# A change to a kernel

A Trainium2 kernel in raw Bass for eight cores. Each change is traced through the code before it is run; then its result is given, and at the end why.

## The inputs

From the reference program:

~~~python
D_MODEL = 1024
BATCH = 8
SEQ = 2048
DEPTH = 2
DEC_BATCH = 128
DEC_SEQ = 4
PAST_LEN = 16384
PAGE_SIZE = 128
HEAD_DIM = 64
W_A = 3 * D_MODEL // 8
W_B = 3 * D_MODEL // 8
W_C = D_MODEL // 4
A_HEADS = W_A // HEAD_DIM
B_HEADS = W_B // HEAD_DIM
C_HEADS = W_C // HEAD_DIM
MIX_WIDTH = W_A + W_B + W_C
A_KERNEL = 31
B_KERNEL = 3
CHUNK = 128
EPS = 1e-6
SPLIT_SIZES = (W_A, W_A, W_A, W_B, W_B, W_B, W_B, W_C, W_C, W_C)
IN_WIDTH = sum(SPLIT_SIZES)
kernel_name = "hybrid_conformer_shortconv_chunkmlp_step"
def setup_inputs(seed: int = 0) -> dict:
    key = jax.random.key(seed)
    ks = jax.random.split(key, 20)
    f32 = jnp.float32
    nrm = lambda k, s: jax.random.normal(k, s, f32)
    return {
        "x_prompt": nrm(ks[0], (BATCH, SEQ, D_MODEL)),
        "x_sample": nrm(ks[1], (DEC_BATCH, DEC_SEQ, D_MODEL)),
        "state_a_conv": 0.5 * nrm(ks[2], (DEPTH, DEC_BATCH, A_KERNEL - 1, W_A)),
        "state_b_conv": 0.5 * nrm(ks[3], (DEPTH, DEC_BATCH, B_KERNEL - 1, W_B)),
        "norm_g": 1.0 + 0.05 * nrm(ks[4], (DEPTH, D_MODEL)),
        "w_in": nrm(ks[5], (DEPTH, D_MODEL, IN_WIDTH)) * D_MODEL ** -0.5,
        "a_conv_w": nrm(ks[6], (DEPTH, A_KERNEL, W_A)) * A_KERNEL ** -0.5,
        "a_conv_b": 0.02 * nrm(ks[7], (DEPTH, W_A)),
        "a_ln_g": 1.0 + 0.05 * nrm(ks[8], (DEPTH, W_A)),
        "a_ln_b": 0.02 * nrm(ks[9], (DEPTH, W_A)),
        "b_conv_w": nrm(ks[10], (DEPTH, B_KERNEL, W_B)) * B_KERNEL ** -0.5,
        "c_ln_g": 1.0 + 0.05 * nrm(ks[11], (DEPTH, W_C)),
        "c_ln_b": 0.02 * nrm(ks[12], (DEPTH, W_C)),
        "c_ws": nrm(ks[13], (DEPTH, C_HEADS, CHUNK, CHUNK)) * CHUNK ** -0.5,
        "c_bs": 1.0 + 0.1 * nrm(ks[14], (DEPTH, C_HEADS, CHUNK)),
        "w_out": nrm(ks[15], (DEPTH, MIX_WIDTH, D_MODEL)) * MIX_WIDTH ** -0.5,
        "final_g": 1.0 + 0.05 * nrm(ks[16], (D_MODEL,)),
    }
~~~

## The kernel

This version passes the check below. Parts that the changes do not touch are left out, as marked.

~~~python
import numpy as np
from contextlib import ExitStack
import concourse.bass as bass
import concourse.mybir as mybir
from concourse.bass_utils import run_bass_kernel_spmd
F32 = mybir.dt.float32
BF16 = mybir.dt.bfloat16
AF = mybir.ActivationFunctionType
ALU = mybir.AluOpType
NCORES = 8
D = 1024
INW = 3456
NCT = INW // 128
WA = 384
WC = 256
DEPTH = 2
SEQ = 2048
NSEG = 16
DSEQ = 4
NS = NSEG * DSEQ
KA = 31
KB = 3
NB = 512
NBLK = SEQ // NB
NT = NB // 128
EPS = 1e-6
CT_AV, CT_AG, CT_AZ = 0, 3, 6
CT_BH, CT_BB, CT_BC, CT_BZ = 9, 12, 15, 18
CT_CU, CT_CV, CT_CZ = 21, 23, 25
GROUPS = [(CT_AV, 3), (CT_AG, 3), (CT_CV, 2), (CT_BH, 3), (CT_BC, 3), (CT_BB, 3), (CT_BZ, 3), (CT_CU, 2),
          (CT_CZ, 2), (CT_AZ, 3)]
STAGED = GROUPS[:5]
AW = NB + 32
SW = 36
SFLAT = NSEG * SW
A4W = SFLAT
SBLK = (2, 1)
PH = (False, False)
HX = (KA - 1) // 2
EW = AW // 2
class Op:
    __slots__ = ("eng", "fn", "deps", "multi", "dma", "idx", "sig", "prewait")
    def __init__(self, eng, fn, multi, dma, idx):
        self.eng, self.fn, self.multi, self.dma, self.idx = eng, fn, multi, dma, idx
        self.deps = set()
        self.sig = None
        self.prewait = None
class Sched:
    COMPUTE = ("pe", "act", "dve", "pool")
    MAXV = 4000
    NDMA = {"sp": 40, "pool": 24, "act": 8}
    def __init__(self):
        self.ops = []
        self.lastw = {}
        self.rd = {}
    def add(self, eng, fn, reads=(), writes=(), multi=False, dma=False):
        op = Op(eng, fn, multi, dma, len(self.ops))
        psr = [k for k in reads if isinstance(k, tuple) and k[0] == "psb"]
        if psr:
            reads = [k for k in reads if not (isinstance(k, tuple) and k[0] == "psb")]
            writes = list(writes) + psr
        for k in reads:
            w = self.lastw.get(k)
            if w is not None:
                op.deps.add(w)
        for k in writes:
            w = self.lastw.get(k)
            if w is not None:
                op.deps.add(w)
            op.deps.update(self.rd.get(k, ()))
        for k in reads:
            self.rd.setdefault(k, []).append(op.idx)
        for k in writes:
            self.lastw[k] = op.idx
            self.rd[k] = []
        op.deps.discard(op.idx)
        self.ops.append(op)
        return op
    def emit(self, nc, stack, block):
# ... lines 80 to 101 left out
        def getsem(name):
            if name not in sems:
                sems[name] = stack.enter_context(nc.semaphore(name))
            return sems[name]
# ... lines 106 to 166 left out
def build_program():
    nc = bass.Bass("TRN2", target_bir_lowering=False)
    S = Sched()
    def din(name, shape):
        return nc.dram_tensor(name, shape, F32, kind="ExternalInput").ap()
    def dout(name, shape):
        return nc.dram_tensor(name, shape, F32, kind="ExternalOutput").ap()
# ... lines 174 to 177 left out
    st_bt = din("st_bt", [DEPTH, 128, 3 * NSEG * 2])
    gn = din("gn", [DEPTH + 1, D])
    gc = din("gc", [128, 8])
    w_in = din("w_in", [DEPTH, NCT, 128, 1024])
# ... lines 182 to 195 left out
    sa_n = dout("sa_n", [DEPTH, 128, 3 * NS])
    sb_n = dout("sb_n", [DEPTH, 128, 3 * NSEG * 2])
    sv_s = dout("sv_s", [DEPTH, NS, WC])
    w1s = nc.dram_tensor("w1s", [NCT, 128, 1024], BF16).ap()
    xs = nc.dram_tensor("xs", [SEQ, D], F32).ap()
    hs = nc.dram_tensor("hs", [SEQ + NS, D], BF16).ap()
    ad4 = nc.dram_tensor("ad4", [2, 32, 12, AW], BF16).ap()
    ad4s = nc.dram_tensor("ad4s", [32, 12, SFLAT], BF16).ap()
    adx = nc.dram_tensor("adx", [2, 3, 2, 128, EW], BF16).ap()
    ads = nc.dram_tensor("ads", [3, 2, 128, SFLAT // 2], BF16).ap()
    cbd = nc.dram_tensor("cbd", [2, 3, 2, 128, NB // 2], F32).ap()
    csd = nc.dram_tensor("csd", [3, 2, 128, NS // 2], F32).ap()
    lns = nc.dram_tensor("lns", [2, 2, NT, 128], F32).ap()
    stack = ExitStack()
    with stack:
        def sb(name, shape, dt=F32):
            return stack.enter_context(nc.sbuf_tensor(name, shape, dt))
# ... lines 213 to 216 left out
        h_tm = sb("h_tm", [128, NH, D], BF16)
        h_fm = [sb("h_fm%d" % i, [128, 8, NB], BF16) for i in range(2)]
        h_fs = sb("h_fs", [128, 8, NS], BF16)
        mix = sb("mix", [128, 8, NB], BF16)
        mix_s = sb("mix_s", [128, 8, NS], BF16)
        A4 = sb("A4", [128, 12, A4W], BF16)
        A4f = A4[:].rearrange("p g t -> p (g t)")
        A4p = A4f[:, 0:12 * AW].rearrange("p (g t) -> p g t", t=AW)
        A8 = A4f[:, 0:24 * EW].rearrange("p (g t) -> p g t", t=EW)
        A8s = A4f.rearrange("p (g t) -> p g t", g=24)
        W4 = sb("W4", [128, 12, 8, 32], BF16)
        W8 = W4[:].rearrange("p b m c -> p (b m c)").rearrange("p (g s c) -> p g s c", g=24, s=4)
        a_ext = sb("a_ext", [128, 3, AW], BF16)
        aph = a_ext[:].rearrange("p c (f x) -> p c f x", f=2)
        a_s = sb("a_s", [128, 3 * SFLAT], BF16)
        asph = a_s[:].rearrange("p (f n) -> p f n", f=2)
        z_ext = sb("z_ext", [128, 3, NB + 2], BF16)
        z_s = sb("z_s", [128, 3 * NSEG * 6], BF16)
        t1 = sb("t1", [128, N1, NB])
        bb = sb("bb", [128, 3, NB])
        tC = sb("tC", [128, 2, NB])
        cb = sb("cb", [128, 3, NB])
        cbh = sb("cbh", [128, 3, NB], BF16)
        sq = sb("sq", [128, 3, NB], BF16)
        mvb = sb("mvb", [128, 2, NB])
        lnr = sb("lnr", [128, 2, 128])
        vn_bf = sb("vn_bf", [128, NT, WC], BF16)
        g_a = sb("g_a", [128, D])
        g_b = sb("g_b", [128, D])
        id_bf = sb("id_bf", [128, 128], BF16)
# ... lines 247 to 282 left out
        NBANK = 8
        pb = [stack.enter_context(nc.psum_tensor("pb%d" % i, [128, 512], F32)) for i in range(NBANK)]
        ring = {"bank": 0, "x": 0, "h": 0, "t": 0, "c": 0}
        span = {"bank": NBANK}
        SB = NBANK - 1
        def turn(name, n):
            v = ring[name]
            ring[name] = (v + 1) % n
            return v
        def bank():
            v = ring["bank"] % span["bank"]
            ring["bank"] = v + 1
            return v
        def pk(b):
            return ("psb", b)
        def act(out, in_, fn, reads, writes, **kw):
            S.add("act", lambda e: e.activation(out=out, in_=in_, func=fn, **kw), reads=reads, writes=writes)
        def tt(out, a, b, op, reads, writes, eng="dve"):
            S.add(eng, lambda e: e.tensor_tensor(out=out, in0=a, in1=b, op=op), reads=reads, writes=writes)
        def ts(out, a, s1, s2, op0, op1, reads, writes, eng="dve"):
            if op1 is None:
                S.add(eng, lambda e: e.tensor_scalar(out, a, s1, None, op0), reads=reads, writes=writes)
            else:
                S.add(eng, lambda e: e.tensor_scalar(out, a, s1, s2, op0, op1), reads=reads, writes=writes)
        def stt(out, a, s, b, op0, op1, reads, writes):
            S.add("dve", lambda e: e.scalar_tensor_tensor(out=out, in0=a, scalar=s, in1=b, op0=op0, op1=op1),
                  reads=reads, writes=writes)
        def dma(q, out, in_, reads, writes):
            S.add(q, lambda e: e.dma_start(out=out, in_=in_), reads=reads, writes=writes, dma=True)
        def mm(out, lhsT, rhs, start, stop, reads, writes, **kw):
            S.add("pe", lambda e: e.matmul(out, lhsT, rhs, start=start, stop=stop, **kw), reads=reads, writes=writes)
        def v4(ap):
            return ap.rearrange("p (g i) -> p g i", i=DSEQ)
        def load_win(l, c0, n):
            staged = l == 1 and (c0, n) in STAGED
            src = (w1s if staged else w_in[l])[c0:c0 + n].rearrange("c p e -> p c e")
            dma("pool", w_in_sb[:, c0:c0 + n].rearrange("p c k e -> p c (k e)"), src,
                [("w1s", c) for c in range(c0, c0 + n)] if staged else [], [("win", c) for c in range(c0, c0 + n)])
        def load_wout(l, hf, after=()):
            dma("pool", w_out_sb[:, :, hf * 512:(hf + 1) * 512], w_out[l][:, :, hf * 512:(hf + 1) * 512], list(after),
                [("wout", hf)])
        def prestage(i, after):
            c0, n = STAGED[i]
            dma("pool", w1s[c0:c0 + n].rearrange("c p e -> p c e"), w_in[1, c0:c0 + n].rearrange("c p e -> p c e"),
                after, [("w1s", c) for c in range(c0, c0 + n)])
        def x_load(src, rows, q, reads=()):
            i = turn("x", NX)
            dma(q, xr[0:rows, i, :], src, list(reads), [("xr", i)])
            return i
# ... lines 332 to 342 left out
        def h_scale(i, rows, c, g, gk):
            ht = turn("h", NH)
            stt(h_tm[0:rows, ht, :], xr[0:rows, i, :], rs[0:rows, c:c + 1], g[0:rows, :], ALU.mult, ALU.mult,
                [("xr", i), ("rs", c), gk], [("htm", ht)])
            return ht
        def h_first(i, rows):
            return h_scale(i, rows, rms(i, rows), g_a, "g_a")
        def h_turn(ht, rows=128):
            bk = bank()
            view = pb[bk][:].bitcast(BF16).rearrange("p (k t) -> p k t", t=128)
            for k in range(8):
                S.add("pe", lambda e, k=k: e.transpose(view[:, k, 0:rows], h_tm[0:rows, ht, k * 128:(k + 1) * 128],
                                                       id_bf[0:rows, 0:rows]),
                      reads=[("htm", ht), "id_bf"], writes=[pk(bk)])
            return bk, view
        def h_out(turned, par, j, split):
            bk, view = turned
            dst = h_fm[par][:, :, j * 128:(j + 1) * 128]
            if not split:
                act(dst, view, AF.Copy, [pk(bk)], [("hfm", par, j), ("hfm", par, j, 1)])
                return
            act(dst[:, 0:4], view[:, 0:4], AF.Copy, [pk(bk)], [("hfm", par, j)])
            S.add("dve", lambda e: e.tensor_copy(dst[:, 4:8], view[:, 4:8]), reads=[pk(bk)], writes=[("hfm", par, j, 1)])
        def h_load(b):
            S.add("sp", lambda e: e.dma_start_transpose(out=h_fm[b % 2][:, :, :], in_=hs[b * NB:(b + 1) * NB, :]),
                  reads=[("hs", b * NT + j) for j in range(NT)], writes=hkeys(b), dma=True)
        def h_load_s():
            S.add("sp", lambda e: e.dma_start_transpose(out=h_fs[:, :, :], in_=hs[SEQ:SEQ + NS, :]),
                  reads=[("hs", 16)], writes=["hfs"], dma=True)
        def hkeys(b):
            return [("hfm", b % 2, j) for j in range(NT)] + [("hfm", b % 2, j, 1) for j in range(NT)]
        def proj(ct, b):
            bk = bank()
            for k in range(8):
                mm(pb[bk][:, :], w_in_sb[:, ct, k, :], h_fm[b % 2][:, k, :], k == 0, k == 7,
                   [("win", ct)] + hkeys(b), [pk(bk)])
            return bk
        def proj_s(ct, bk, off):
            for k in range(8):
                mm(pb[bk][:, off:off + NS], w_in_sb[:, ct, k, :], h_fs[:, k, :], k == 0, k == 7,
                   [("win", ct), "hfs"], [pk(bk)])
        def fill_a4(b):
            d = ad4[b % 2]
            for q in range(4):
                dma("sp", d.rearrange("k (c q) t -> q k c t", q=4)[q], a_ext[32 * q:32 * q + 32, :, :],
                    [("aext", c) for c in range(3)], [("ad4", b % 2, q)])
            n = 12 * AW - 3
            for j in range(4):
                dma("sp", A4f[32 * j:32 * j + 32, 0:n], d.rearrange("k g t -> k (g t)")[:, j:j + n],
                    [("ad4", b % 2, q) for q in range(4)], [("a4", q, j) for q in range(4)])
        def fq(ap):
            return ap.rearrange("p (q f) -> p f q", f=2)
        def store_a8(c, b):
            dma("sp", adx[b % 2, c].rearrange("f p x -> p f x"), aph[:, c], [("aext", c)], [("adx", b % 2, c)])
        def load_a8(src, w, keys):
            n = 8 * w - 3
            for f in range(2):
                sv = src[:, f].rearrange("c (k g) x -> k c (g x)", g=8)
                for i in range(4):
                    dst = A4f[64 * f + 16 * i:64 * f + 16 * i + 16, 0:24 * w].rearrange("p (c n) -> p c n", c=3)
                    dma("sp", dst[:, :, 0:n], sv[:, :, i:i + n], keys(f), [("a8", f, i)])
        def fill_a8(b):
            load_a8(adx[b % 2], EW, lambda f: [("adx", b % 2, c) for c in range(3)])
        def fill_a8_s():
            for f in range(2):
                dma("sp", ads[:, f].rearrange("c p n -> p c n"), asph[:, f].rearrange("p (c n) -> p c n", c=3),
                    ["as"], [("ads", f)])
            load_a8(ads, SFLAT // 2, lambda f: [("ads", f)])
        def copy_a4(i):
            q, j = divmod(i, 4)
            av = A4p.rearrange("p (c q) t -> p c q t", q=4)
            n = NB + 28
            dst, src = av[32 * j:32 * j + 32, :, q, 0:n], a_ext[32 * q:32 * q + 32, :, j:j + n]
            keys = [("aext", c) for c in range(3)]
            if i % 3:
                act(dst, src, AF.Copy, keys, [("a4", q, j)])
            else:
                S.add("dve", lambda e: e.tensor_copy(dst, src), reads=keys, writes=[("a4", q, j)])
        def fill_a4_s():
            for q in range(4):
                dma("sp", ad4s.rearrange("k (c q) t -> q k c t", q=4)[q],
                    a_s[32 * q:32 * q + 32, :].rearrange("p (c t) -> p c t", c=3), ["as"], [("ad4s", q)])
            n = 12 * SFLAT - 3
            for j in range(4):
                dma("sp", A4f[32 * j:32 * j + 32, 0:n], ad4s.rearrange("k g t -> k (g t)")[:, j:j + n],
                    [("ad4s", q) for q in range(4)], [("a4", q, j) for q in range(4)])
        def glu(c, l, bv, bg):
            t = turn("t", N1)
            act(t1[:, t, :], pb[bg][:, :], AF.Tanh, [pk(bg)], [("t1", t)], scale=0.5)
            if PH[l]:
                stt(aph[:, c, :, HX:HX + NB // 2], fq(t1[:, t, :]), 1.0, fq(pb[bv][:, :]), ALU.add, ALU.mult,
                    [("t1", t), pk(bv)], [("aext", c)])
                return t
            stt(a_ext[:, c, KA - 1:KA - 1 + NB], t1[:, t, :], 1.0, pb[bv][:, :], ALU.add, ALU.mult,
                [("t1", t), pk(bv)], [("aext", c)])
            return t
        def avg(l, b, smp, hook):
            sbk = SB
            for c in range(3):
                bv = proj(CT_AV + c, b)
                if smp:
                    proj_s(CT_AV + c, sbk, c * NS)
                bg = proj(CT_AG + c, b)
                if smp:
                    proj_s(CT_AG + c, sbk, 192 + c * NS)
                t = glu(c, l, bv, bg)
                if PH[l]:
                    store_a8(c, b)
                if b == NBLK - 1:
                    stt(a32p[:, c, :], t1[:, t, NB - KA + 1:NB], 1.0, pb[bv][:, NB - KA + 1:NB], ALU.add, ALU.mult,
                        [("t1", t), pk(bv)], ["a32p"])
                hook(c)
            if PH[l]:
                fill_a8(b)
            else:
                fill_a4(b)
            if b == NBLK - 1:
                ts(a32p[:], a32p[:], 0.5, None, ALU.mult, None, ["a32p"], ["a32p"])
                dma("sp", sa_p[l], a32p[:].rearrange("p c k -> p (c k)"), ["a32p"], [("sa_p", l)])
            if smp:
                act(th_s[:], pb[sbk][:, 192:384], AF.Tanh, [pk(sbk)], ["th_s"], scale=0.5)
                if PH[l]:
                    for f in range(2):
                        stt(asph[:, f].rearrange("p (g x) -> p g x", x=SW // 2)[:, :, HX:HX + 2], v4(th_s[:])[:, :, f::2], 1.0,
                            v4(pb[sbk][:, 0:192])[:, :, f::2], ALU.add, ALU.mult, ["th_s", pk(sbk)], ["as"])
                else:
                    asg = a_s[:].rearrange("p (g r) -> p g r", r=SW)[:, :, KA - 1:KA - 1 + DSEQ]
                    stt(asg, v4(th_s[:]), 1.0, v4(pb[sbk][:, 0:192]), ALU.add, ALU.mult, ["th_s", pk(sbk)], ["as"])
                stt(cb_s[:], th_s[:], 1.0, pb[sbk][:, 0:192], ALU.add, ALU.mult, ["th_s", pk(sbk)], ["cb_s"])
                ts(cb_s[:], cb_s[:], 0.5, None, ALU.mult, None, ["cb_s"], ["cb_s"])
                dma("sp", sa_n[l], cb_s[:], ["cb_s"], [("sa_n", l)])
        def cv(l, b, smp):
            bks = [bank(), bank()]
            wv = [w_in_sb[:, CT_CV:CT_CV + 2, k, :] for k in range(8)]
            wk = [("win", CT_CV), ("win", CT_CV + 1)]
            for j in range(NT):
                bk, off = bks[j // 2], (j % 2) * WC
# ... lines 480 to 484 left out
                S.add("dve", lambda e, bk=bk, off=off, j=j: e.bn_stats(st6[:, j, :], pb[bk][:, off:off + WC]),
                      reads=[pk(bk)], writes=[("st6", j)])
                S.add("dve", lambda e, j=j: e.bn_aggr(mv[:, j, :], st6[:, j, :]), reads=[("st6", j)], writes=["mv"])
            ts(rsc[:], mv[:, :, 1], 1.0, EPS, ALU.mult, ALU.add, ["mv"], ["rsc"], eng="pool")
            tt(rsc[:], rsc[:], nhalf[:, 0:NT], ALU.pow, ["rsc", "nhalf"], ["rsc"], eng="pool")
            if smp:
                sbk = bank()
                for k in range(8):
                    mm(pb[sbk][0:NS, 0:WC].rearrange("p (a e) -> p a e", a=2), h_fs[:, k, :], wv[k], k == 0, k == 7,
                       wk + ["hfs"], [pk(sbk)])
                S.add("dve", lambda e: e.bn_stats(st6_s[:], pb[sbk][0:NS, 0:WC]), reads=[pk(sbk)], writes=["st6_s"])
                S.add("dve", lambda e: e.bn_aggr(mv_s[:], st6_s[:]), reads=["st6_s"], writes=["mv_s"])
                ts(rsc_s[:], mv_s[:, 1:2], 1.0, EPS, ALU.mult, ALU.add, ["mv_s"], ["rsc_s"], eng="pool")
# ... lines 498 to 511 left out
                tt(ncv_s[:], ncv_s[:], tC[0:64, 0, WC:2 * WC], ALU.add, ["ncv_s", ("tC", 0)], ["ncv_s"])
                dma("sp", sv_s[l], ncv_s[:], ["ncv_s"], [("sv_s", l)])
        def bhc(l, b, smp, norm, hook):
            sbk = SB
            for c in range(3):
                bh_ = proj(CT_BH + c, b)
                if smp:
                    proj_s(CT_BH + c, sbk, c * NS)
                bc_ = proj(CT_BC + c, b)
                if smp:
                    proj_s(CT_BC + c, sbk, 192 + c * NS)
                t = turn("t", N1)
                act(t1[:, t, :], pb[bh_][:, :], AF.Copy, [pk(bh_)], [("t1", t)])
                if c == 0:
                    norm()
                else:
                    zconv(l, c - 1)
                hook(c)
                tt(z_ext[:, c, 2:2 + NB], pb[bc_][:, :], t1[:, t, :], ALU.mult, [("t1", t), pk(bc_)], [("zext", c)])
                if b == NBLK - 1:
                    tt(z32p[:, c, :], pb[bc_][:, NB - 2:NB], t1[:, t, NB - 2:NB], ALU.mult, [("t1", t), pk(bc_)], ["z32p"])
            if b == NBLK - 1:
                dma("sp", sb_p[l], z32p[:].rearrange("p c k -> p (c k)"), ["z32p"], [("sb_p", l)])
            if smp:
                act(th_s[:], pb[sbk][:, 0:192], AF.Copy, [pk(sbk)], ["th_s"])
                zg = z_s[:].rearrange("p (g r) -> p g r", r=6)[:, :, 2:6]
                tt(zg, v4(pb[sbk][:, 192:384]), v4(th_s[:]), ALU.mult, ["th_s", pk(sbk)], ["zs"])
                tt(tC_s[:, 0:96].rearrange("p (g i) -> p g i", i=2), v4(pb[sbk][:, 192:384])[:, :, 2:4], v4(th_s[:])[:, :, 2:4],
                   ALU.mult, ["th_s", pk(sbk)], ["tC_s"])
                dma("sp", sb_n[l], tC_s[:, 0:96], ["tC_s"], [("sb_n", l)])
        def zconv(l, c):
            ts(bb[:, c, :], z_ext[:, c, 0:NB], colsA[:, l, c, 3:4], None, ALU.mult, None, [("zext", c), "colsA"],
               [("bb", c)])
            for k in (1, 2):
                stt(bb[:, c, :], z_ext[:, c, k:k + NB], colsA[:, l, c, 3 + k:4 + k], bb[:, c, :], ALU.mult, ALU.add,
                    [("zext", c), "colsA", ("bb", c)], [("bb", c)])
        def zconv_end(l, smp):
            S.add("dve", lambda e: e.tensor_copy(z_ext[:, :, 0:2], z_ext[:, :, NB:NB + 2]),
                  reads=[("zext", c) for c in range(3)], writes=[("zext", c) for c in range(3)])
            if smp:
                zv = z_s[:].rearrange("p (c g r) -> p c g r", c=3, r=6)
                bv = bb_s[:].rearrange("p (c g i) -> p c g i", c=3, i=DSEQ)
# ... lines 554 to 620 left out
        def shift_a(l):
            if PH[l]:
                av = a_ext[:].rearrange("p c (f x) -> p (c f) x", f=2)
                S.add("dve", lambda e: e.tensor_copy(av[:, :, 0:HX], av[:, :, NB // 2:NB // 2 + HX]),
                      reads=[("aext", c) for c in range(3)], writes=[("aext", c) for c in range(3)])
                return
            S.add("dve", lambda e: e.tensor_copy(a_ext[:, :, 0:KA - 1], a_ext[:, :, NB:NB + KA - 1]),
                  reads=[("aext", c) for c in range(3)], writes=[("aext", c) for c in range(3)])
        def bbz(l, b, c):
            b1, b2 = proj(CT_BB + c, b), proj(CT_BZ + c, b)
            return b1, b2
        def bbz_ew(c, b1, b2):
            t = turn("t", N1)
            act(t1[:, t, :], pb[b2][:, :], AF.Silu, [pk(b2)], [("t1", t)])
            tt(bb[:, c, :], pb[b1][:, :], bb[:, c, :], ALU.mult, [pk(b1), ("bb", c)], [("bb", c)])
            tt(mix[:, 3 + c, :], bb[:, c, :], t1[:, t, :], ALU.mult, [("bb", c), ("t1", t)], [("mix", 3 + c)])
        def bbz_s():
            sbk = SB
            for c in range(3):
                proj_s(CT_BB + c, sbk, c * NS)
                proj_s(CT_BZ + c, sbk, 192 + c * NS)
            act(th_s[:], pb[sbk][:, 192:384], AF.Silu, [pk(sbk)], ["th_s"])
            tt(bb_s[:], pb[sbk][:, 0:192], bb_s[:], ALU.mult, [pk(sbk), "bb_s"], ["bb_s"])
            tt(mix_s[:, 3:6, :].rearrange("p c t -> p (c t)"), bb_s[:], th_s[:], ALU.mult, ["bb_s", "th_s"], ["mixB_s"])
        def ln_rows(bk):
            for o, src, nm in ((0, cbh, "cbh"), (128, sq, "sq")):
                for c in range(3):
                    for j in range(NT):
                        mm(pb[bk][32 * j:32 * j + 32, o:o + 128], ones_bf[:, 0:32], src[:, c, j * 128:(j + 1) * 128],
                           c == 0, c == 2, ["ones_bf", (nm, c)], [pk(bk)], tile_position=(0, 32 * j))
# ... lines 651 to 658 left out
        def ln_mean(psm, psq, mean, var, bk, km, kv):
            act(mean, psm, AF.Copy, [pk(bk)], [km], scale=1.0 / WA)
            tt(var, mean, mean, ALU.mult, [km], [kv])
            stt(var, psq, 1.0 / WA, var, ALU.mult, ALU.subtract, [pk(bk), kv], [kv])
        def ln_rstd(var, kv):
            act(var, var, AF.Sqrt, [kv, "eps"], [kv], bias=eps_col[:, :], scale=1.0)
            S.add("dve", lambda e: e.reciprocal(var, var), reads=[kv], writes=[kv])
        def ln_spread(l, b):
            if PH[l]:
                dst = lns[b % 2].rearrange("a j t -> a (j t)").rearrange("a (f j t) -> f j a t", f=2, j=4)
                for f in range(2):
                    dma("sp", dst[f], lnr[16 * f:128:32, :, 0:64], ["lnm", "lnv"], [("lns", b % 2, f)])
            else:
                src = lnr[0:128:32]
                dma("sp", lns[b % 2].rearrange("a j t -> j a t"), src, ["lnm", "lnv"], [("lns", b % 2, f) for f in range(2)])
            dma("sp", mvb[:].rearrange("p a t -> p (a t)"), bass.AP(lns.tensor, (b % 2) * 2 * NB, [[0, 128], [1, 2 * NB]]),
                [("lns", b % 2, f) for f in range(2)], ["mvb"])
        def ln_apply(l, c):
            tt(cb[:, c, :], cb[:, c, :], mvb[:, 0, :], ALU.subtract, [("cb", c), "mvb"], [("cb", c)])
            tt(cb[:, c, :], cb[:, c, :], mvb[:, 1, :], ALU.mult, [("cb", c), "mvb"], [("cb", c)])
            act(cb[:, c, :], cb[:, c, :], AF.Silu, [("cb", c), "colsA"], [("cb", c)], bias=colsA[:, l, c, 2:3],
                scale=colsA[:, l, c, 1:2])
        def cuz(l, b, hc):
            b0 = bank()
            for j in range(NT):
                for hh in range(2):
                    h = 2 * hc + hh
                    mm(pb[b0][64 * hh:64 * hh + 64, j * 128:(j + 1) * 128], vn_bf[:, j, h * 64:(h + 1) * 64], wmT[:, h, :],
                       True, True, [("vn", j), "wmT"], [pk(b0)])
            b1, b2 = proj(CT_CU + hc, b), proj(CT_CZ + hc, b)
            tv = tC[:, hc, :].rearrange("p (j t) -> p j t", t=128)
            stt(tv, pb[b0][:, :].rearrange("p (j t) -> p j t", t=128), colsC[:, l, hc, 0:1],
                cbias[:, l, hc, :].unsqueeze(1).broadcast_to([128, NT, 128]), ALU.mult, ALU.add,
                [pk(b0), "colsC", ("cbias", l)], [("tC", hc)])
            tt(tC[:, hc, :], pb[b1][:, :], tC[:, hc, :], ALU.mult, [pk(b1), ("tC", hc)], [("tC", hc)])
            t = turn("t", N1)
            act(t1[:, t, :], pb[b2][:, :], AF.Silu, [pk(b2)], [("t1", t)])
            tt(mix[:, 6 + hc, :], tC[:, hc, :], t1[:, t, :], ALU.mult, [("tC", hc), ("t1", t)], [("mix", 6 + hc)])
        def cuz_s(l):
            sbk = SB
            for h in range(4):
                hc, hh = h // 2, h % 2
                mm(pb[sbk][64 * hh:64 * hh + 64, hc * NS:(hc + 1) * NS], vn_s[:, h * 64:(h + 1) * 64], wblk[:, h, :],
                   True, True, ["vn_s", "wblk"], [pk(sbk)])
            for hc in range(2):
                proj_s(CT_CU + hc, sbk, 128 + hc * NS)
                proj_s(CT_CZ + hc, sbk, 256 + hc * NS)
            for hc in range(2):
                stt(v4(tC_s[:, hc * NS:(hc + 1) * NS]), v4(pb[sbk][:, hc * NS:(hc + 1) * NS]), colsC[:, l, hc, 0:1],
                    cbias[:, l, hc, 0:DSEQ].unsqueeze(1).broadcast_to([128, NSEG, DSEQ]), ALU.mult, ALU.add,
                    [pk(sbk), "colsC", ("cbias", l)], ["tC_s"])
            tt(tC_s[:], pb[sbk][:, 128:256], tC_s[:], ALU.mult, [pk(sbk), "tC_s"], ["tC_s"])
            act(th_s[:, 0:128], pb[sbk][:, 256:384], AF.Silu, [pk(sbk)], ["th_s"])
            tt(mix_s[:, 6:8, :].rearrange("p c t -> p (c t)"), tC_s[:], th_s[:, 0:128], ALU.mult, ["tC_s", "th_s"],
               ["mixC_s"])
        def az(b, c):
            return proj(CT_AZ + c, b)
        def az_ew(l, c, bk):
# ... lines 717 to 723 left out
        def az_s():
            sbk = SB
            for c in range(3):
                proj_s(CT_AZ + c, sbk, c * NS)
            act(th_s[:], pb[sbk][:, 0:192], AF.Silu, [pk(sbk)], ["th_s"])
# ... lines 729 to 756 left out
        KORD = [3, 4, 5, 6, 7, 0, 1, 2]
        def o_mm(bk, hf, rows, lhs, keys, ks, start, stop):
            for k in ks:
                mm(pb[bk][0:rows, :], lhs(k), w_out_sb[:, k, hf * 512:(hf + 1) * 512], start and k == ks[0],
                   stop and k == ks[-1], keys(k) + [("wout", hf)], [pk(bk)])
        def o_add(bk, hf, rows, i):
            sl = slice(hf * 512, (hf + 1) * 512)
            tt(xr[0:rows, i, sl], pb[bk][0:rows, :], xr[0:rows, i, sl], ALU.add, [pk(bk), ("xr", i)], [("xr", i)])
        def o_tile(i, rows, lhs, keys):
            for hf in range(2):
                bk = bank()
                o_mm(bk, hf, rows, lhs, keys, KORD, True, True)
                o_add(bk, hf, rows, i)
# ... lines 770 to 783 left out
        def o_load(l, slot):
            if l == 0:
                return x_load(x_p[slot * 128:slot * 128 + 128, :], 128, "pool")
            return x_load(xs[slot * 128:slot * 128 + 128, :], 128, "pool", [("xs", slot)])
        def mix_p(j):
            return (lambda k: mix[:, k, j * 128:(j + 1) * 128]), (lambda k: [("mix", k)])
        def mix_smp():
            return (lambda k: mix_s[:, k, :]), (lambda k: ["mixB_s" if 3 <= k < 6 else ("mixC_s" if k >= 6 else "mixA_s")])
        def o_stage(l, b, ox, hooks, smp):
            done = None
            for j in range(NT):
                o_tile(ox[j], 128, *mix_p(j))
                fin = o_norm(l, b * NT + j, ox[j], 128)
                if j in hooks:
                    hooks[j]()
                if done:
                    done()
                done = fin
            if smp:
                o_tile(NX, NS, *mix_smp())
                done()
                done = o_norm(l, 16, NX, NS)
            done()
        def o_tail(l, b, ox):
            bks = [[bank(), bank()] for _ in range(2)]
            for ks, first, fin in ((KORD[0:5], True, False), (KORD[5:8], False, True)):
# ... lines 810 to 852 left out
        def build_w8(l, c, eng="dve"):
            S.add(eng, lambda e: e.tensor_tensor(
                out=W8[:, 8 * c:8 * c + 8].rearrange("p g s (k f) -> p (g s) k f", f=2),
                in0=id16[:].unsqueeze(1).unsqueeze(3).broadcast_to([128, 32, 16, 2]),
                in1=wcol[:, 64 * c:64 * c + 64].rearrange("p (n f) -> p n f", f=2).unsqueeze(2).broadcast_to([128, 32, 16, 2]),
                op=ALU.mult),
                reads=["wcol", "id16"], writes=[("w4", c)])
        def build_masks():
            tt(id16[:], id32[:, 0:16], id32[:, 16:32], ALU.add, ["id32"], ["id16"], eng="pool")
            tt(pm2[:, 0:8], id16[:, 0:8], id16[:, 8:16], ALU.add, ["id16"], ["pm2"], eng="pool")
            tt(pm2[:, 8:12], pm2[:, 0:4], pm2[:, 4:8], ALU.add, ["pm2"], ["pm2"], eng="pool")
            tt(pm2[:, 12:14], pm2[:, 8:10], pm2[:, 10:12], ALU.add, ["pm2"], ["pm2"], eng="pool")
            for dst, n, key in ((pm, 16, "pm"), (pms, 128, "pms")):
                ts(dst[:], pm2[:, 12:14].unsqueeze(2).broadcast_to([128, 2, n]), 2.0, None, ALU.mult, None, ["pm2"], [key],
                   eng="pool")
        def build_w(l, c, eng="dve"):
            if PH[l]:
                build_w8(l, c, eng)
            else:
                build_w4(l, c, eng)
        def load_wcol(l):
            if PH[l]:
                dma("sp", wcol[:], wc8[l], [], ["wcol"])
            else:
                dma("sp", wcol[:, 0:96], wc4[l], [], ["wcol"])
        def build_w4(l, c, eng="dve"):
            S.add(eng, lambda e: e.tensor_tensor(
                out=W4[:, 4 * c:4 * c + 4].rearrange("p b m c -> p (b m) c"),
                in0=id32[:].unsqueeze(1).broadcast_to([128, 32, 32]),
                in1=wcol[:, 32 * c:32 * c + 32].unsqueeze(2).broadcast_to([128, 32, 32]), op=ALU.mult),
                reads=["wcol", "id32"], writes=[("w4", c)])
        def load_mix(l):
            dma("sp", tC[:, 0, :], wst[l], [], [("tC", 0)])
            dma("sp", tC[0:64, 1, 0:256], wss[l], [], [("tC", 1)])
        def build_mix(l):
            tt(wmT[:], tC[:, 0, :].rearrange("p (h t) -> p h t", h=4), maskT[:].unsqueeze(1).broadcast_to([128, 4, 128]),
               ALU.mult, [("tC", 0), "maskT"], ["wmT"])
            tt(wblk[:], tC[0:64, 1, 0:256].rearrange("p (h t) -> p h t", h=4),
               maskT[0:64, 0:64].unsqueeze(1).broadcast_to([64, 4, 64]), ALU.mult, [("tC", 1), "maskT"], ["wblk"])
        def build_cbias(l):
            bk = bank()
            mm(pb[bk][:, :], ones_bf[:], wmT[:].rearrange("p h t -> p (h t)"), True, True, ["ones_bf", "wmT"], [pk(bk)])
            for h in range(4):
                hc, p0 = h // 2, 64 * (h % 2)
                stt(cbias[p0:p0 + 64, l, hc, :], pb[bk][p0:p0 + 64, h * 128:(h + 1) * 128], colsC[p0:p0 + 64, l, hc, 1:2],
                    cbias[p0:p0 + 64, l, hc, :], ALU.mult, ALU.add, [pk(bk), "colsC", ("cbias", l)], [("cbias", l)])
        def load_hist(l):
            cbk = [("cb", c) for c in range(3)]
            dma("sp", cb[:].rearrange("p c t -> p (c t)")[:, 0:3 * 480], st_at[l].rearrange("p c k -> p (c k)"), [], cbk)
            dma("sp", bb_s[:, 0:96], st_bt[l], [], ["bb_s"])
            dma("sp", tC[0:64, 0, :], bass.AP(cgb.tensor, l * 2 * WC, [[0, 64], [1, 2 * WC]]),
                [], [("tC", 0)])
            dma("sp", sa_o[l], st_a[l, :, DSEQ:KA - 1, :], [], [("sa_o", l)])
        def put_hist(l):
# ... lines 907 to 914 left out
            S.add("dve", lambda e: e.tensor_copy(z_s[:].rearrange("p (g r) -> p g r", r=6)[:, :, 0:2],
                                                 bb_s[:, 0:96].rearrange("p (g r) -> p g r", r=2)),
                  reads=["bb_s"], writes=["zs"])
        def g_row(dst, i, key):
            dma("sp", dst[:], bass.AP(gn.tensor, i * D, [[0, 128], [1, D]]), [], [key])
        for t_, v_, k_ in ((nhalf, -0.5, ["nhalf"]), (eps_col, EPS, ["eps"]), (id_bf, 0.0, ["id_bf"]),
# ... lines 921 to 935 left out
        def h_zero(j):
            ht = turn("h", NH)
            i, c = hx[j], cs[j]
            ts(h_tm[:, ht, :], xr[:, i, :], rs[:, c:c + 1], None, ALU.mult, None, [("xr", i), ("rs", c)], [("htm", ht)])
            bk, view = h_turn(ht)
            return bk, view
        def h_zero_out(j, turned):
            bk, view = turned
            tt(h_fm[0][:, :, j * 128:(j + 1) * 128], view, gcol[:].unsqueeze(2).broadcast_to([128, 8, 128]), ALU.mult,
               [pk(bk), "gcol"], [("hfm", 0, j), ("hfm", 0, j, 1)])
        def half(ct, bk, hf):
            for k in range(8):
                mm(pb[bk][:, hf * 256:(hf + 1) * 256], w_in_sb[:, ct, k, :], h_fm[0][:, k, hf * 256:(hf + 1) * 256],
                   k == 0, k == 7, [("win", ct), ("hfm", 0, 2 * hf), ("hfm", 0, 2 * hf + 1)], [pk(bk)])
        def first_avg():
            gb = {}
            def halves(c, hf):
                if hf == 0:
                    gb[c] = (bank(), bank())
                half(CT_AV + c, gb[c][0], hf)
                half(CT_AG + c, gb[c][1], hf)
# ... lines 957 to 966 left out
            glu(0, 0, *gb[0])
            if PH[0]:
                store_a8(0, 0)
            halves(1, 1)
            glu(1, 0, *gb[1])
            if PH[0]:
                store_a8(1, 0)
            halves(2, 0)
            halves(2, 1)
            glu(2, 0, *gb[2])
            if PH[0]:
                store_a8(2, 0)
                fill_a8(0)
        first_avg()
        load_win(0, CT_CV, 2)
        dma("sp", colsA[:].rearrange("p l c k -> p l (c k)"), cols.rearrange("l p k -> p l k"), [], ["colsA"])
        dma("sp", colsC[:].rearrange("p l c k -> p l (c k)"), colsc.rearrange("l p k -> p l k"), [], ["colsC"])
        load_wcol(0)
        dma("sp", cbias[:].rearrange("p l c k -> p l (c k)"), cbs_d.rearrange("l p k -> p l k"), [("hfm", 0, 3)],
            [("cbias", 0), ("cbias", 1)])
        load_mix(0)
        g_row(g_a, 0, "g_a")
        for a in range(4):
            S.add("pool", lambda e, a=a: e.affine_select(out=id32[:], in_=id32[:], pattern=[[-1, 32]],
                                                         compare_op=ALU.not_equal, fill=0.5, base=-32 * a,
                                                         channel_multiplier=1), reads=["id32"], writes=["id32"])
        build_masks()
        S.add("pool", lambda e: e.affine_select(out=maskT[:], in_=maskT[:], pattern=[[1, 128]], compare_op=ALU.is_ge,
                                                fill=0.0, base=0, channel_multiplier=-1), reads=["maskT"], writes=["maskT"])
        for c0, n in GROUPS[3:7]:
            load_win(0, c0, n)
        def x_tile(slot):
            return x_load(x_p[slot * 128:(slot + 1) * 128, :], 128, "pool")
        hx = [x_tile(NT + j) for j in range(NT)]
        for c0, n in GROUPS[7:]:
            load_win(0, c0, n)
        seq = [(l, b) for l in range(DEPTH) for b in range(NBLK)]
        pre = iter(range(len(STAGED)))
        a4i = iter(range(16))
        for idx, (l, b) in enumerate(seq):
            prev = seq[idx - 1] if idx else None
            nxt = seq[idx + 1] if idx + 1 < len(seq) else None
            smp = b == SBLK[l]
            pend = b == SBLK[l] + 1
            swap = l == 0 and b == NBLK - 1
            own_h = idx and nxt and nxt[0] == 0
            ox = []
            hts = []
            span["bank"] = NBANK - 1 if smp else NBANK
            def o_next():
                if prev:
                    ox.append(o_load(prev[0], prev[1] * NT + len(ox)))
            def chain(j, when):
                if when:
                    hts.append(h_first(hx[j], 128))
            def turn_out(j, when):
                if when:
                    h_out(h_turn(hts[j]), nxt[1] % 2, j, idx == 0)
            def avg_hook(c):
                chain(c, own_h)
                o_next()
                if c == 2:
                    turn_out(0, own_h)
# ... lines 1030 to 1055 left out
            def copies(n):
                if start and not PH[0]:
                    for _ in range(n):
                        copy_a4(next(a4i))
            copies(2)
            def bhc_hook(c):
                turn_out(c + 2, own_h and c < 2)
                copies(3)
# ... lines 1064 to 1069 left out
            if b == 0:
                build_cbias(l)
            def z_last():
                zconv(l, 2)
                zconv_end(l, smp)
            def conv_now():
                if PH[l]:
                    conv_ph(l, b)
                else:
                    conv(l)
                shift_a(l)
                if smp:
                    if PH[l]:
                        fill_a8_s()
                    else:
                        fill_a4_s()
                if b == NBLK - 1 and nxt:
                    S.add("dve", lambda e: e.memset(a_ext[:], 0.0), writes=[("aext", c) for c in range(3)])
            def rows():
                sbank = bank()
                n = 64 if PH[l] else 128
                if PH[l]:
                    ln_rows_ph(sbank)
                else:
                    ln_rows(sbank)
                ln_mean(pb[sbank][:, 0:n], pb[sbank][:, n:2 * n], lnr[:, 0, 0:n], lnr[:, 1, 0:n], sbank, "lnm", "lnv")
                ln_rstd(lnr[:, 1, 0:n], "lnv")
                ln_spread(l, b)
            if prev:
                o_stage(prev[0], prev[1], ox, {0: z_last, 1: conv_now, 2: rows}, pend)
            else:
                z_last()
            if b == NBLK - 1 and nxt:
                S.add("dve", lambda e: e.memset(z_ext[:, :, 0:2], 0.0), writes=[("zext", c) for c in range(3)])
            if prev and prev[0] != l:
                load_wout(1, 0)
                load_wout(1, 1)
            if l == 0 and idx and b + 2 < NBLK:
                hx = [x_tile((b + 2) * NT + j) for j in range(NT)]
            if l == 0 and b in (1, 2):
                for _ in range(3 if b == 1 else 2):
                    prestage(next(pre), ["mvb"])
            pbs = bbz(l, b, 0)
            bbz_ew(0, *pbs)
            copies(3)
            lead_s = l == 0 and b == SBLK[0] - 1
            if lead_s:
                hts.append(h_first(NX, NS))
            pbs = bbz(l, b, 1)
            bbz_ew(1, *pbs)
            copies(2)
            chain(0, start)
            if swap:
                build_w(1, 0, "pool")
            pbs = bbz(l, b, 2)
            bbz_ew(2, *pbs)
            chain(1, start)
            if lead_s:
                bk, view = h_turn(hts[-1], NS)
                act(h_fs[:], view[:, :, 0:NS], AF.Copy, [pk(bk)], ["hfs"])
            if not prev:
                conv_now()
            if smp:
                bbz_s()
            if swap:
                load_win(1, CT_BB, 3)
                load_win(1, CT_BZ, 3)
            cuz(l, b, 0)
            if not prev:
                rows()
            turn_out(0, start)
            chain(2, start)
            if swap:
                build_w(1, 1, "pool")
            if idx:
                ln_apply(l, 0)
            cuz(l, b, 1)
            turn_out(1, start)
            chain(3, start)
            if smp:
                cuz_s(l)
            if swap:
                load_win(1, CT_CU, 2)
                load_win(1, CT_CZ, 2)
                load_mix(1)
                build_w(1, 2, "pool")
            if idx:
                ln_apply(l, 1)
            zb = [az(b, 0), az(b, 1)]
            turn_out(2, start)
            zb.append(az(b, 2))
            if swap:
                load_win(1, CT_AZ, 3)
            turn_out(3, start)
            if start:
                hx = [x_tile(2 * NT + j) for j in range(NT)]
                load_wout(0, 0)
                load_wout(0, 1)
                g_row(g_b, 1, "g_b")
                ln_apply(l, 0)
                ln_apply(l, 1)
            ln_apply(l, 2)
            for c in range(3):
                az_ew(l, c, zb[c])
            if smp:
                az_s()
                if PH[l]:
                    conv_s_ph(l)
                else:
                    conv_s(l)
            if b == SBLK[l] - 1:
                load_hist(l)
            if l == 0 and b == NBLK - 1:
                g_row(g_a, 2, "g_a")
        ox = [o_load(1, (NBLK - 1) * NT + j) for j in range(NT)]
        o_tail(1, NBLK - 1, ox)
        with nc.Block() as block:
            S.emit(nc, stack, block)
    return nc
_CACHE = {}
def _get_program():
    if "nc" not in _CACHE:
        _CACHE["nc"] = build_program()
    return _CACHE["nc"]
def kernel(x_prompt, x_sample, state_a_conv, state_b_conv, norm_g, w_in, a_conv_w, a_conv_b, a_ln_g, a_ln_b,
# ... lines 1195 to 1198 left out
    def perm(a):
        a = f(a).copy()
        for l in range(DEPTH):
            if PH[l]:
                r = a[l].reshape(-1, 3, 16, 2, 4)
                a[l] = r.transpose(0, 1, 3, 4, 2).reshape(a[l].shape)
        return a
    def col3(a):
        return f(a).reshape(DEPTH, -1, 3, 128).transpose(0, 3, 2, 1)
# ... lines 1208 to 1212 left out
    az = slice(2 * WA, 3 * WA)
# ... lines 1214 to 1264 left out
    R = res.results
    def chan(a, n):
        return a.reshape(DEPTH, 128, 3, n).transpose(0, 3, 2, 1).reshape(DEPTH, n, WA)
# ... lines 1268 to 1279 left out
~~~

## The check

Each version is built for the chip and then run in the instruction-level simulator with its race detector on. The run must end, and the outputs must be finite and agree with the reference within bounds. A version can fail by a data race, a semaphore race, a deadlock, NaN or inf, wrong values, a read of memory that it has not written, or a refusal by the build. The simulator fills memory that was never written with NaN and refuses most reads of bytes that still belong to an earlier tile.

## Change 1, to the kernel above

~~~diff
--- before.py
+++ after.py
@@ -199,8 +199,6 @@
     w1s = nc.dram_tensor("w1s", [NCT, 128, 1024], BF16).ap()
     xs = nc.dram_tensor("xs", [SEQ, D], F32).ap()
     hs = nc.dram_tensor("hs", [SEQ + NS, D], BF16).ap()
-    ad4 = nc.dram_tensor("ad4", [2, 32, 12, AW], BF16).ap()
-    ad4s = nc.dram_tensor("ad4s", [32, 12, SFLAT], BF16).ap()
     adx = nc.dram_tensor("adx", [2, 3, 2, 128, EW], BF16).ap()
     ads = nc.dram_tensor("ads", [3, 2, 128, SFLAT // 2], BF16).ap()
     cbd = nc.dram_tensor("cbd", [2, 3, 2, 128, NB // 2], F32).ap()
@@ -221,7 +219,7 @@
         mix_s = sb("mix_s", [128, 8, NS], BF16)
         A4 = sb("A4", [128, 12, A4W], BF16)
         A4f = A4[:].rearrange("p g t -> p (g t)")
-        A4p = A4f[:, 0:12 * AW].rearrange("p (g t) -> p g t", t=AW)
+        A4p = A4[:]
         A8 = A4f[:, 0:24 * EW].rearrange("p (g t) -> p g t", t=EW)
         A8s = A4f.rearrange("p (g t) -> p g t", g=24)
         W4 = sb("W4", [128, 12, 8, 32], BF16)
@@ -381,15 +379,13 @@
             for k in range(8):
                 mm(pb[bk][:, off:off + NS], w_in_sb[:, ct, k, :], h_fs[:, k, :], k == 0, k == 7,
                    [("win", ct), "hfs"], [pk(bk)])
-        def fill_a4(b):
-            d = ad4[b % 2]
+        def fill_a4():
+            av = A4p.rearrange("p (c q) t -> p c q t", q=4)
+            n = NB + 28
             for q in range(4):
-                dma("sp", d.rearrange("k (c q) t -> q k c t", q=4)[q], a_ext[32 * q:32 * q + 32, :, :],
-                    [("aext", c) for c in range(3)], [("ad4", b % 2, q)])
-            n = 12 * AW - 3
-            for j in range(4):
-                dma("sp", A4f[32 * j:32 * j + 32, 0:n], d.rearrange("k g t -> k (g t)")[:, j:j + n],
-                    [("ad4", b % 2, q) for q in range(4)], [("a4", q, j) for q in range(4)])
+                for j in range(4):
+                    dma("sp", av[32 * j:32 * j + 32, :, q, 0:n], a_ext[32 * q:32 * q + 32, :, j:j + n],
+                        [("aext", c) for c in range(3)], [("a4", q, j)])
         def fq(ap):
             return ap.rearrange("p (q f) -> p f q", f=2)
         def store_a8(c, b):
@@ -419,13 +415,13 @@
             else:
                 S.add("dve", lambda e: e.tensor_copy(dst, src), reads=keys, writes=[("a4", q, j)])
         def fill_a4_s():
+            av = A4[:].rearrange("p (c q) t -> p c q t", q=4)
+            asv = a_s[:].rearrange("p (c t) -> p c t", c=3)
+            n = SFLAT - 3
             for q in range(4):
-                dma("sp", ad4s.rearrange("k (c q) t -> q k c t", q=4)[q],
-                    a_s[32 * q:32 * q + 32, :].rearrange("p (c t) -> p c t", c=3), ["as"], [("ad4s", q)])
-            n = 12 * SFLAT - 3
-            for j in range(4):
-                dma("sp", A4f[32 * j:32 * j + 32, 0:n], ad4s.rearrange("k g t -> k (g t)")[:, j:j + n],
-                    [("ad4s", q) for q in range(4)], [("a4", q, j) for q in range(4)])
+                for j in range(4):
+                    dma("sp", av[32 * j:32 * j + 32, :, q, 0:n], asv[32 * q:32 * q + 32, :, j:j + n],
+                        ["as"], [("a4", q, j)])
         def glu(c, l, bv, bg):
             t = turn("t", N1)
             act(t1[:, t, :], pb[bg][:, :], AF.Tanh, [pk(bg)], [("t1", t)], scale=0.5)
@@ -455,7 +451,7 @@
             if PH[l]:
                 fill_a8(b)
             else:
-                fill_a4(b)
+                fill_a4()
             if b == NBLK - 1:
                 ts(a32p[:], a32p[:], 0.5, None, ALU.mult, None, ["a32p"], ["a32p"])
                 dma("sp", sa_p[l], a32p[:].rearrange("p c k -> p (c k)"), ["a32p"], [("sa_p", l)])
@@ -488,7 +484,7 @@
             ts(rsc[:], mv[:, :, 1], 1.0, EPS, ALU.mult, ALU.add, ["mv"], ["rsc"], eng="pool")
             tt(rsc[:], rsc[:], nhalf[:, 0:NT], ALU.pow, ["rsc", "nhalf"], ["rsc"], eng="pool")
             if smp:
-                sbk = bank()
+                sbk = SB
                 for k in range(8):
                     mm(pb[sbk][0:NS, 0:WC].rearrange("p (a e) -> p a e", a=2), h_fs[:, k, :], wv[k], k == 0, k == 7,
                        wk + ["hfs"], [pk(sbk)])
@@ -515,11 +511,7 @@
             sbk = SB
             for c in range(3):
                 bh_ = proj(CT_BH + c, b)
-                if smp:
-                    proj_s(CT_BH + c, sbk, c * NS)
                 bc_ = proj(CT_BC + c, b)
-                if smp:
-                    proj_s(CT_BC + c, sbk, 192 + c * NS)
                 t = turn("t", N1)
                 act(t1[:, t, :], pb[bh_][:, :], AF.Copy, [pk(bh_)], [("t1", t)])
                 if c == 0:
@@ -533,6 +525,9 @@
             if b == NBLK - 1:
                 dma("sp", sb_p[l], z32p[:].rearrange("p c k -> p (c k)"), ["z32p"], [("sb_p", l)])
             if smp:
+                for c in range(3):
+                    proj_s(CT_BH + c, sbk, c * NS)
+                    proj_s(CT_BC + c, sbk, 192 + c * NS)
                 act(th_s[:], pb[sbk][:, 0:192], AF.Copy, [pk(sbk)], ["th_s"])
                 zg = z_s[:].rearrange("p (g r) -> p g r", r=6)[:, :, 2:6]
                 tt(zg, v4(pb[sbk][:, 192:384]), v4(th_s[:]), ALU.mult, ["th_s", pk(sbk)], ["zs"])
@@ -985,7 +980,6 @@
         dma("sp", cbias[:].rearrange("p l c k -> p l (c k)"), cbs_d.rearrange("l p k -> p l k"), [("hfm", 0, 3)],
             [("cbias", 0), ("cbias", 1)])
         load_mix(0)
-        g_row(g_a, 0, "g_a")
         for a in range(4):
             S.add("pool", lambda e, a=a: e.affine_select(out=id32[:], in_=id32[:], pattern=[[-1, 32]],
                                                          compare_op=ALU.not_equal, fill=0.5, base=-32 * a,
@@ -993,13 +987,14 @@
         build_masks()
         S.add("pool", lambda e: e.affine_select(out=maskT[:], in_=maskT[:], pattern=[[1, 128]], compare_op=ALU.is_ge,
                                                 fill=0.0, base=0, channel_multiplier=-1), reads=["maskT"], writes=["maskT"])
-        for c0, n in GROUPS[3:7]:
+        for c0, n in GROUPS[3:]:
             load_win(0, c0, n)
         def x_tile(slot):
             return x_load(x_p[slot * 128:(slot + 1) * 128, :], 128, "pool")
         hx = [x_tile(NT + j) for j in range(NT)]
-        for c0, n in GROUPS[7:]:
-            load_win(0, c0, n)
+        load_wout(0, 0)
+        load_wout(0, 1)
+        dma("sp", g_a[:], bass.AP(gn.tensor, 0, [[0, 128], [1, D]]), [("win", CT_BZ)], ["g_a"])
         seq = [(l, b) for l in range(DEPTH) for b in range(NBLK)]
         pre = iter(range(len(STAGED)))
         a4i = iter(range(16))
@@ -1096,7 +1091,7 @@
                 ln_rstd(lnr[:, 1, 0:n], "lnv")
                 ln_spread(l, b)
             if prev:
-                o_stage(prev[0], prev[1], ox, {0: z_last, 1: conv_now, 2: rows}, pend)
+                o_stage(prev[0], prev[1], ox, {0: z_last, 2: conv_now, 3: rows} if PH[l] else {0: z_last, 1: conv_now, 2: rows}, pend)
             else:
                 z_last()
             if b == NBLK - 1 and nxt:
@@ -1106,24 +1101,23 @@
                 load_wout(1, 1)
             if l == 0 and idx and b + 2 < NBLK:
                 hx = [x_tile((b + 2) * NT + j) for j in range(NT)]
-            if l == 0 and b in (1, 2):
-                for _ in range(3 if b == 1 else 2):
-                    prestage(next(pre), ["mvb"])
             pbs = bbz(l, b, 0)
             bbz_ew(0, *pbs)
             copies(3)
             lead_s = l == 0 and b == SBLK[0] - 1
             if lead_s:
                 hts.append(h_first(NX, NS))
+            if l == 0 and b in (1, 2):
+                for _ in range(3 if b == 1 else 2):
+                    prestage(next(pre), ["mvb"])
             pbs = bbz(l, b, 1)
             bbz_ew(1, *pbs)
             copies(2)
-            chain(0, start)
             if swap:
                 build_w(1, 0, "pool")
             pbs = bbz(l, b, 2)
             bbz_ew(2, *pbs)
-            chain(1, start)
+            chain(0, start)
             if lead_s:
                 bk, view = h_turn(hts[-1], NS)
                 act(h_fs[:], view[:, :, 0:NS], AF.Copy, [pk(bk)], ["hfs"])
@@ -1137,15 +1131,14 @@
             cuz(l, b, 0)
             if not prev:
                 rows()
-            turn_out(0, start)
-            chain(2, start)
+            chain(1, start)
             if swap:
                 build_w(1, 1, "pool")
             if idx:
                 ln_apply(l, 0)
             cuz(l, b, 1)
-            turn_out(1, start)
-            chain(3, start)
+            turn_out(0, start)
+            chain(2, start)
             if smp:
                 cuz_s(l)
             if swap:
@@ -1155,7 +1148,10 @@
                 build_w(1, 2, "pool")
             if idx:
                 ln_apply(l, 1)
-            zb = [az(b, 0), az(b, 1)]
+            zb = [az(b, 0)]
+            turn_out(1, start)
+            chain(3, start)
+            zb.append(az(b, 1))
             turn_out(2, start)
             zb.append(az(b, 2))
             if swap:
@@ -1163,8 +1159,6 @@
             turn_out(3, start)
             if start:
                 hx = [x_tile(2 * NT + j) for j in range(NT)]
-                load_wout(0, 0)
-                load_wout(0, 1)
                 g_row(g_b, 1, "g_b")
                 ln_apply(l, 0)
                 ln_apply(l, 1)
~~~

### Trace

1. The diff, in order.
 - DRAM buffers `ad4` and `ad4s` are deleted.
 - `A4p` changes from a view of row pitch AW=544 to `A4[:]`, pitch 576.
 - `fill_a4` becomes 16 SBUF-to-SBUF DMAs on sp, without the DRAM bounce. `fill_a4_s` changes the same way, and the call loses its argument.
 - `cv` uses bank `SB`=7 for the sample columns, not a ring bank.
 - `bhc` moves the six sample projections after its loop.
 - `g_a` is loaded later, on a `("win", CT_BZ)` read. All of `GROUPS[3:]` loads before `hx`, and `load_wout(0, …)` moves to start-up.
 - The `o_stage` hooks differ only where `PH[l]`; `prestage` moves down.
 - In the first block `chain` and `turn_out` move later.

2. Does the new `A4p` agree with its writers? AW = 512+32 = 544 and A4W = 16*36 = 576. `copy_a4` and `fill_a4` both write through `A4p` with n = 540, so block 0 and later blocks share pitch 576. A tap group m reads columns 4m to 4m+511, at most 28+511 = 539, inside 540. Columns 540 to 575 are not needed by that window. The body of `conv` is left out; it follows the pitch if it indexes `A4p`, as the printed writer `copy_a4` does.

3. `fill_a4` by hand. For q=0, j=0, `a_ext[0:32, :, 0:540]` goes to partitions 0 to 31, groups 0, 4, 8. For q=1, j=2, source partitions 32 to 63, columns 2 to 541, go to partitions 64 to 95, groups 1, 5, 9. For q=3, j=3, source columns are 3 to 542, below 544. Shapes are [32, 3, 540] on both sides. The partition is dim 0 of each access pattern, as the Trainium skill requires for an SBUF-side DMA (DMA: Bandwidth & Descriptors). No destination byte is named twice. Offsets j are whole bf16 elements, so the alignment rule holds.

4. Are the source bytes written? Columns 30 to 541 come from `glu` and 0 to 29 from `shift_a` or the layer's `memset(a_ext[:])`. Column 542 enters at j=3 only. The old fill read all 544 columns of every row, so the same byte was already read; between layers the printed memset covers it. Its first-layer initialisation is in lines left out, which the diff does not touch.

5. Is the old layout's tail relied on? Old `fill_a4_s` wrote across group boundaries up to 12*576-3. The new one writes 573 columns of each group, leaving 573 to 575 alone. A sample read reaches 15*36 + 28 + 3 = 571. That fits. The last source slice is 3:576, within 576. `conv_s` is left out; only a read wider than its taps need would pass 572.

6. Do the direct copies race? Each DMA reads `("aext", c)` for all c and writes its own `("a4", q, j)`. `add` makes `shift_a`, which writes all aext keys, depend on every one of the 16 readers through `rd`. A later glu likewise. In `conv_now` the order is conv, `shift_a`, `fill_a4_s`: the sample fill writes the same a4 keys, so it depends on conv's readers, and `["as"]` names the sample source. The next block's fill depends on `conv_s` through the same keys. Completion is carried by semaphores made in `emit`, which is left out. More sp DMAs rotate through the 40 semaphores: 8 more per fill, 72 in all, about 2 more per semaphore or 32 counts. No new ordering form is introduced.

7. Does `SB` in `cv` lose data? In a sample block the ring spans 7 banks, so bank 7 is never handed out. `avg` finishes with SB: Tanh on columns 192:384 and two `stt` on it. Each PSUM reader is recorded as a writer of `("psb", 7)`, so cv's matmul follows them. The group starts with k==0 and the bank's earlier groups are finished, so clearing the written bits harms nothing.

8. Who reads cv's SB later? The sample normalisation belongs to the part left out around `cv_norm`, and `bhc` calls `norm()` at c == 0. Under the old `bhc`, `proj_s` for c=0 was issued before `norm()`; in SB that would have overwritten cv's data. The diff moves all six `proj_s` after the loop, hence after `norm()`, and the bank key makes them wait for those reads. This closes for a reader in `norm`. The lines that would show a reader later than that (`late_s`) are left out.

9. Moved `proj_s` results: Copy reads 0:192, the products read 192:384, and both follow the three trips, with offsets 0, 64, 128 and 192, 256, 320. All six groups are written before the first read. `SB` is next written by `bbz_s`, after those readers by key.

10. First-block order now: chain 0, chain 1, turn 0, chain 2, turn 1, chain 3, turn 2, turn 3. Every turn follows its chain, and at most two `h_tm` rows are pending, as before. Could the bank ring overwrite `zb`? From `az(b,0)`: az0, turn 1, az1, turn 2, az2, turn 3 take six successive banks of eight, and `az_ew` follows with only `ln_apply` between. No wrap reaches az0. The new `hx` loads still come after the last chain.

11. `g_a` is first needed by `chain(0, start)`; it is written by the sp DMA under key `"g_a"`, which `h_scale` reads. Its `("win", CT_BZ)` read depends on a pool load issued earlier in program order, since GROUPS[3:] includes (18, 3). No cycle can form, because deps point only backwards.

12. `load_wout(0, …)` has key `("wout", hf)`, read by `o_mm` only from block 1; no earlier reader exists. Layer 1's load comes after layer 0's last `o_stage`. `prestage` still reads "mvb" after that block's `rows` and issues 3 then 2 of the 5 stages. The `PH` branch is False for both layers, so the hooks are unchanged.

13. Weighing: no printed line gives a fault. The riskiest new accesses are the pitch of `A4p` as `conv` reads it, and cv's sample data in SB. The second is closed by `proj_s` now following `norm()` in `bhc`; the first by `copy_a4` and `fill_a4` sharing `A4p`. The forecast is a pass, with the remaining risk in lines left out.

Verdict before the run: it passes the check (chance of passing: 81 in 100).

### Result

The version passed the check.

## Why change 1 passed

A near version failed with a data race:

~~~text
RaceCondition: Single-core race (core 0)
WRITE(A4) without proper synchronization with prior op READ(A4) which is PE instruction #1343, but this WRITE is only synchronized with PE instructions through #1342. The current op is SDMA packets on HWDGE queue of SP (qSPDynamicHW) engines 0,1,2,3,4,5,6,7,8,9,10,11,12,13,14,15 (#66 on engine 0).
Prior Instruction I-3755 :  PE Matmult out=[dt.float32@pb4_set+16384:[[512, 32], [1, 512]]] in=[dt.bfloat16@A4_set+4924:[[6912, 128], [1, 512]], dt.bfloat16@W4_set+2528:[[3072, 128], [1, 32]]] start_tensor_calc=False stop_tensor_calc=True tile_size=(128, 32) tile_position=(0, 32)  update:S[c_pe_0]++1
[cut]
~~~

From that version to this one:

~~~diff
--- before.py
+++ after.py
@@ -220,5 +220,5 @@
         A4 = sb("A4", [128, 12, A4W], BF16)
         A4f = A4[:].rearrange("p g t -> p (g t)")
-        A4p = A4f[:, 0:12 * AW].rearrange("p (g t) -> p g t", t=AW)
+        A4p = A4[:]
         A8 = A4f[:, 0:24 * EW].rearrange("p (g t) -> p g t", t=EW)
         A8s = A4f.rearrange("p (g t) -> p g t", g=24)
~~~

The place most easily broken is the reuse of `A4` by the sample fill, where each DMA now declares the key of one quarter only. Each old loading DMA declared `[("a4", q, j) for q in range(4)]` and so waited for every reader. Each new one declares only `[("a4", q, j)]`, which is safe if no quarter's bytes in one layout overlap another quarter's bytes in the other. `A4p = A4[:]` ensures that: group g starts at 576g for `fill_a4`, `copy_a4` and `fill_a4_s`.

The near version kept pitch 544 in `A4p`, while its `fill_a4_s` already wrote at pitch 576. The message's matmul reads from element 4924 = 9*544 + 28: group 9, c=2, q=1, last tap group, as its weight offset 2528 and `tile_position=(0, 32)` agree. At pitch 576, sample group 8 (q=0) fills 4608 to 5180, overlapping 4924 to 5180 of that read. Its key `("a4", 0, j)` does not cover a q=1 reader. That fits a wait reaching PE #1342 but not #1343.

The message names the queue, not the DMA, and `conv`, which declares the reader's keys, is left out. Of the printed sp DMAs that write `A4`, only the sample fill at q=0 overlaps that read under another quarter's key, so it is the likely writer. The rule, from the code's `add`, is that dependencies follow keys, not bytes.

On a chip. No chip run of this version is shown, and a pass in the simulator leaves that open.

The trace in hindsight. The forecast was right. No step's conclusion is false, but two clauses are inexact. In step 6, "A later glu likewise" does not hold through `rd`: `shift_a` writes the aext keys and empties `rd`, so a later `glu` follows the 16 readers through `shift_a`. In step 10, `az_ew` does not follow with "only `ln_apply` between": the `hx` loads and `g_row(g_b, 1, "g_b")` also stand there, and they take no bank. Steps 2 and 6 came nearest. Step 2 compared the pitch only with `copy_a4`, `fill_a4` and `conv`. Step 6 closed the reuse because the sample fill "writes the same a4 keys", without asking whether one key means the same bytes in both fills; the near version would pass that test too. Step 13 likewise leaves `fill_a4_s` out of the pitch argument. Steps 2, 5, 6 and 8 rested on left-out lines (`conv`, `conv_s`, `emit`, `late_s`), and step 4 on a left-out initialisation. The result settles their doubts for the simulator: the `SB` reuse in `cv`, the sample read width and the added sp DMAs raised no error.

To carry over. When a change narrows the set of dependency keys that each DMA declares over a buffer used in two layouts, compute each key's byte range in both layouts and check that the ranges of different keys never overlap.
